# A change to a kernel

A Trainium2 kernel in raw Bass. Each change is traced through the code before it is run; then its result is given, and at the end why.

## The inputs

From the reference program:

~~~python
D_MODEL = 1024
BATCH = 1
SEQ = 256
DEPTH = 2
N_MIXERS = 4
PLE_DIM = 256
EPS = 1e-6
DSA_PATTERNS = ((128, 1), (512, 4), (2048, 16))
DSA_GROUPS = len(DSA_PATTERNS)
DSA_HEADS = 8
DSA_HEAD_DIM = D_MODEL // DSA_HEADS
DSA_IN = DSA_GROUPS * 3 * DSA_HEADS * DSA_HEAD_DIM
MLA_HEADS = D_MODEL // 64
MLA_Q_LORA = D_MODEL // 4
MLA_KV_LORA = D_MODEL // 8
MLA_NOPE = 64
MLA_ROPE = 32
MLA_V = 64
MLA_IN = MLA_Q_LORA + MLA_KV_LORA + MLA_ROPE
MLA_THETA = 10000.0
Q_BLOCK = 128
RET_HEADS = D_MODEL // 256
RET_QK = 256
RET_V = 512
RET_IN = RET_HEADS * (2 * RET_QK + 2 * RET_V)
RET_CHUNK = 128
RET_THETA = 10000.0
SSD_D_INNER = 2 * D_MODEL
SSD_HEAD_DIM = 64
SSD_HEADS = SSD_D_INNER // SSD_HEAD_DIM
SSD_GROUPS = 4
SSD_HEADS_PER_GROUP = SSD_HEADS // SSD_GROUPS
SSD_STATE = 128
SSD_CONV = 4
SSD_CONV_DIM = SSD_D_INNER + 2 * SSD_GROUPS * SSD_STATE
SSD_IN = SSD_D_INNER + SSD_CONV_DIM + SSD_HEADS
SSD_CHUNK = 128
MOE_GROUPS = 4
MOE_EXPERTS_PER_GROUP = 8
~~~

The reference program's inputs, by name, type and shape:

~~~text
x: float32 [1, 256, 1024]
p: float32 [2, 1, 256, 256]
norm_mix: float32 [2, 1024]
norm_moe: float32 [2, 1024]
norm_ple: float32 [2, 1024]
norm_final: float32 [1024]
dsa_w_in: float32 [1024, 9216]
dsa_w_out: float32 [1024, 1024]
mla_w_in: float32 [1024, 416]
mla_q_norm: float32 [256]
mla_w_qb: float32 [256, 1536]
mla_kv_norm: float32 [128]
mla_w_kvb: float32 [128, 2048]
mla_w_out: float32 [1024, 1024]
ret_w_in: float32 [1024, 6144]
ret_gn_w: float32 [2048]
ret_w_out: float32 [2048, 1024]
ssd_w_in: float32 [1024, 5152]
ssd_conv_w: float32 [4, 3072]
ssd_conv_b: float32 [3072]
ssd_dt_bias: float32 [32]
ssd_A_log: float32 [32]
ssd_D: float32 [32]
ssd_norm_w: float32 [2048]
ssd_w_out: float32 [2048, 1024]
moe_w_group: float32 [2, 1024, 4]
moe_b_group: float32 [2, 4]
moe_w_expert: float32 [2, 1024, 32]
moe_b_expert: float32 [2, 32]
moe_w_gate: float32 [2, 32, 1024, 512]
moe_w_up: float32 [2, 32, 1024, 512]
moe_w_down: float32 [2, 32, 512, 1024]
ple_w: float32 [2, 256, 1024]
ple_w_gate: float32 [2, 1024, 1024]
~~~

## The kernel

This version passes the check below. Parts that the changes do not touch are left out, as marked.

~~~python
from contextlib import ExitStack
import numpy as np
import concourse.bass as bass
from concourse import mybir
F32 = mybir.dt.float32
F32R = mybir.dt.float32r
I32 = mybir.dt.int32
U32 = mybir.dt.uint32
ALU = mybir.AluOpType
ACT = mybir.ActivationFunctionType
AX = mybir.AxisListType
P = 128
T = 256
TC = T // P
D = 1024
KD = D // P
# ... lines 17 to 26 left out
MH, NOPE, ROPE, MV = 16, 64, 32, 64
TURN_BANK = (2, 7, 2, 7, 0, 1, 7, 7)
QK = NOPE + ROPE
QL, KVL = 256, 128
MLA_IN = QL + KVL + ROPE
MLA_SCALE = QK ** -0.5
HALF = ROPE // 2
NG, EPG, NE, FF = 4, 8, 32, 512
# ... lines 35 to 66 left out
class Tiles:
# ... lines 68 to 103 left out
    def used(t):
        if t < Tiles.MOE[0]:
            return ("mix_out", TC) if t == Tiles.DSA_OUT else ("low_mixed", 1)
        if Tiles.MLA <= t < Tiles.MLA_OUT:
            return ("lat_ready", "q_ready", "mv_ready")[t - Tiles.MLA], TC
# ... lines 109 to 119 left out
C_GID = C_EID + NE
C_COS = C_GID + NE
C_SIN = C_COS + TC * HALF
C_END = C_SIN + TC * HALF
# ... lines 124 to 130 left out
def shape_constants():
# ... lines 132 to 144 left out
    inv = 10000.0 ** (-np.arange(HALF, dtype=np.float32) / HALF)
    ang = (np.arange(T, dtype=np.float32)[:, None] * inv.astype(np.float32)).reshape(TC, P, HALF).transpose(1, 0, 2)
    c[:, C_COS:C_COS + TC * HALF] = np.cos(ang).reshape(P, -1)
    c[:, C_SIN:C_SIN + TC * HALF] = np.sin(ang).reshape(P, -1)
    return c
def distance_table():
    token = CLASSES * (np.arange(T) % (T // CLASSES)) + np.arange(T) // (T // CLASSES)
    d = np.zeros((P, TC, 4 * P), np.float32)
    for c in range(TC):
        own = slice(c * P, (c + 1) * P)
# ... lines 155 to 167 left out
        self.base, self.before, self.per = it * per, self.n, per
# ... lines 169 to 171 left out
def build(nc, x, out, consts, distances, gains, routers, rows, p_t, dsa_w_in, dsa_w_out, mla_w_in, mla_w_qb,
          mla_w_kvb, mla_w_out, moe_w_gate, moe_w_up, moe_w_down, ple_w, ple_w_gate):
    ctx = ExitStack()
    with ctx:
        def sb(name, shape, dt=F32):
            return ctx.enter_context(nc.sbuf_tensor(name, shape, dt))
        sems = {}
        def S(name):
            if name not in sems:
                sems[name] = ctx.enter_context(nc.semaphore(name))
            return sems[name]
# ... lines 183 to 185 left out
        def one_pass(name, base, at, *dims):
            return nc.alloc_sbuf_tensor_at(name, [P, *dims], F32R, offset=base + 4 * at)[(slice(None),) * (1 + len(dims))]
# ... lines 188 to 191 left out
        cst = sb("cst", [P, C_END])
# ... lines 193 to 198 left out
        ps = ctx.enter_context(nc.psum_tensor("ps", [P, 8, 512], F32))
        ident = cst[:, C_ID:C_ID + P]
        def part(ap, at, *dims):
            n = 1
            for d in dims:
                n *= d
            v = ap[:, at:at + n]
            if len(dims) == 2:
                v = v.rearrange("p (a b) -> p a b", b=dims[1])
            elif len(dims) == 3:
                v = v.rearrange("p (a b c) -> p a b c", b=dims[1], c=dims[2])
            return v
        def scratch(at, *dims):
            return part(scr, at, *dims)
# ... lines 213 to 231 left out
        w_qk = [[part(ring_flat, qk_at(par, g), KD, 2 * DH) for g in range(GROUPS)] for par in range(2)]
        w_v = [part(ring_flat, v_at(par), KD, GROUPS * DH) for par in range(2)]
# ... lines 234 to 243 left out
        hT_lo = one_pass("hT_lo", hT_at, 0, KD, T)
        assert hT_at == hs_at + 4 * KD * T
        a_hT = one_pass("a_hT", hs_at, 0, 2, KD, T)
        a_hT_hi, a_hT_lo = a_hT[:, 0, :, :], a_hT[:, 1, :, :]
        m_qT = scratch(0, MH, T)
        m_kT = scratch(4096, MH, T)
        m_q = scratch(8192, TC, MH * QK)
        m_pT = [scratch(8192, 2, 384), scratch(8960, 2, 384)]
        m_o = scratch(9728, KD, T)
        m_lat = scratch(11264, TC, MLA_IN)
        m_kr = scratch(12096, TC, QK)
        hs_flat = hs[:, :, :, :].rearrange("p c k t -> p (c k t)")
        m_qlT = part(hs_flat, 0, QL // P, T)
        m_kvT = hs_flat[:, 512:512 + T]
        m_ql_hi = one_pass("m_ql_hi", hs_at, 1536, QL // P, T)
        m_ql_lo = one_pass("m_ql_lo", hs_at, 0, QL // P, T)
        w_q_hi = one_pass("w_q_hi", scr_at, 0, QL // P, MH * QK)
        w_q_lo = one_pass("w_q_lo", ring_at, SLOT * Tiles.slot(Tiles.MLA + 1), QL // P, MH * QK)
        m_s = [scratch(11776, 2, 384), part(hs_flat, 768, 2, 384), part(hs_flat, 0, 2, 384)]
# ... lines 263 to 269 stand in the diff
        aside = [[scratch(3328, 2, D), scratch(9224, 1, D), scratch(10248, 1, D)],
                 [scratch(256, 2, D), scratch(11272, 1, D), scratch(6528, 1, D)]]
        e_wide = scratch(0, KD, 512)
        e_wide_d = scratch(0, FF // P, D)
        e_y = scratch(4352, D)
        e_iota = scratch(5376, NSLOT)
        e_wt = [scratch(6528 + T * a, TC, P) for a in range(2)]
        e_sc = scratch(7552, T)
        e_last = scratch(1792, T)
        e_sc_q = scratch(2048, T)
        e_sil = scratch(7808, P)
        e_h = scratch(7936, P)
        e_hT = scratch(8064, P)
        r_lg = scratch(8192, TC, NR)
        r_em = scratch(8264, TC, NE)
        r_m0 = scratch(8328, TC, NE)
        r_m1 = scratch(8392, TC, NE)
        r_m = scratch(8456, TC, NE)
        r_wo = scratch(8520, TC, NE)
# ... lines 289 to 302 left out
        ss = part(small, 0, TC, 2)
# ... lines 304 to 307 left out
        m_ss = part(small, 224, TC, 3)
        m_rs = part(small, 230, TC, 3)
        m_eps = small[:, 236:238]
        m_mx = part(small, 20, 2, 2)
        m_nmx = [part(small, 200 + 4 * j, 2, 2) for j in range(3)]
        m_den = [part(small, 212 + 4 * j, 2, 2) for j in range(3)]
        gp8 = part(small, 40, TC, 8)
        gm8 = part(small, 56, TC, 8)
        ev8 = part(small, 72, TC, 8)
# ... lines 317 to 320 left out
        ef = part(small, 98, TC, 2)
        dif = small[:, 102:104]
        rr = part(small, 104, TC, 2)
        fits = part(small, 108, TC, 2)
        wgt = part(small, 112, TC, 2)
        wov = part(small, 116, TC, 2)
        slot_of = part(small, 120, TC, 2)
        cmax = small[:, 124:125]
        w_in = part(small, 128, TC, 2)
# ... lines 330 to 332 left out
        gi8 = part(small_u, 0, TC, 8)
        ei8 = part(small_u, 16, TC, 8)
        def bank(b, *dims):
            v = ps[:, b, :]
            return v if not dims else part(v, 0, *dims)
# ... lines 338 to 352 left out
        def _(sp):
# ... lines 354 to 377 left out
            sp.dma_start(cst[:, C_ID:C_LOW], consts[:, C_ID:C_LOW]).then_inc(S("ident_in"), 16)
# ... lines 379 to 400 left out
            def load_experts(l):
# ... lines 402 to 405 left out
                if l == 0:
                    sp.wait_ge(S("s_ready"), HEADS)
                    load_aside(l, 1, 0, slice(0, 2))
                    sp.wait_ge(S("s_taken"), HEADS)
                    load_aside(l, 0, 1, slice(2, 3))
                    sp.wait_ge(S("o_ready"), HEADS)
                    load_aside(l, 0, 0, slice(0, 2))
                else:
                    sp.wait_ge(S("m_s_ready"), MH // 2)
                    load_aside(l, 0, 0, slice(0, 2))
                    load_aside(l, 1, 0, slice(0, 2))
                    load_aside(l, 1, 2, slice(3, 4))
# ... lines 418 to 422 left out
                if l == 1:
                    load_aside(l, 0, 1, slice(2, 3))
                load_aside(l, 0, 2, slice(3, 4))
                load_expert_tile(l, late[1])
                load_aside(l, 1, 1, slice(2, 3))
                if l == 0:
                    load_aside(l, 1, 2, slice(3, 4))
# ... lines 430 to 463 left out
            load(Tiles.MLA + 1, mla_w_qb.rearrange("(k p) n -> p k n", p=P), QL // P, MH * QK)
            load(Tiles.MLA + 2, mla_w_kvb.rearrange("(k p) n -> p k n", p=P), 1, MH * (NOPE + MV))
# ... lines 466 to 468 left out
            load_overflow(1)
            load_ple(1)
            for c in range(TC):
                for n in range(2):
                    if c == 1 and n == 0:
                        sp.wait_ge(S("final_a"), 1)
                    else:
                        sp.wait_ge(S("final_d"), 2 * c + n + 1 - c)
                    sp.dma_start(out[0, c * P:(c + 1) * P, 512 * n:512 * n + 512], x_sb[:, c, 512 * n:512 * n + 512]
                                 ).then_inc(S("stored"), 16)
            sp.wait_ge(S("stored"), 32 * TC)
        @block.gpsimd
        def _(pool):
            pool.memset(warm, 0.0).then_inc(S("fills"), 1)
            pool.dma_start(wts[:, :], gains).then_inc(S("wts_in"), 16)
            pool.memset(gp8, -BIG).then_inc(S("fills"), 1)
            pool.memset(ones, 1.0).then_inc(S("fills"), 1)
            pool.wait_ge(landed_dsa[GROUPS], dsa_fills(0, 0, GROUPS))
            pool.dma_start(cst[:, C_LOW:C_END], consts[:, C_LOW:C_END]).then_inc(S("cst_in"), 16)
# ... lines 488 to 506 stand in the diff
                pool.dma_start(r_w, routers[l].rearrange("p (k n) -> p k n", k=KD)).then_inc(S("router_in"), 16)
                pool.wait_ge(S("router_in"), 16 * (l + 1))
                pool.wait_ge(S("wts_in"), 16)
                pool.tensor_tensor(r_w, r_w, part(wts, W_ROUTER + KD * l, KD).unsqueeze(2).to_broadcast([P, KD, NR]),
                                   ALU.mult).then_inc(S("router_ready"), 1)
                if l == 1:
                    turn_queries()
                if l == 0:
                    pool.wait_ge(S("o_ready"), HEADS)
                else:
                    pool.wait_ge(S("m_o_ready"), MH // 2)
                pool.dma_start(e_pT, p_t[l].rearrange("(k p) t -> p k t", p=P)).then_inc(S("pT_in"), 16)
                pool.wait_ge(S("mix_out"), 4 * (l + 1))
                pool.iota(e_iota, [[1, NSLOT]], base=1, channel_multiplier=0,
                          allow_small_or_imprecise_dtypes=True).then_inc(S("iota_ready"), 1)
                if l == 1:
                    pool.wait_ge(S("down_ready"), NE + ASIDE[1] // 3 + 1)
                    pool.dma_start(f_gain, rows[0:1, 2 * NR:2 * NR + D].partition_broadcast(P)
                                   ).then_inc(S("f_gain_in"), 16)
# ... lines 526 to 534 left out
        def _(act):
# ... lines 536 to 553 left out
            def take_turned(u, c):
                act.wait_ge(S("hT_turned"), 4 * (1, 3, 4)[u] + 2 * c + 2)
                act.copy(hT[:, 4:8, c * P:(c + 1) * P], bank(5 + 2 * c, 4, P)).then_inc(S("xT_copied_a"), 1)
            def copy_back(l, c):
                for n in range(2):
                    act.wait_ge(S("x_added"), 8 * l + 2 * c + n + 1)
                    ins = act.copy(bank(2 * c + n), x_sb[:, c, 512 * n:512 * n + 512])
# ... lines 561 to 582 left out
            def high_qk(h, g, par, first=False):
# ... lines 584 to 588 left out
                act.copy(w_qk_hi[(GROUPS * par + g) % 2], w_qk[par][g]).then_inc(S("w_qk_high"), 1)
            def high_v(h, par, first=False):
# ... lines 591 to 593 left out
                act.copy(w_v_hi, w_v[par]).then_inc(S("w_v_high"), 1)
# ... lines 595 to 599 left out
            def copy_pT(h):
                act.wait_ge(S("pT_ready"), TC * h + 1)
                act.copy(a_pT[:, 0:4, :], bank(5, 4, P)).then_inc(S("pT_copied_a"), 1)
            def copy_o(h):
                act.wait_ge(S("o_ready"), h + 1)
                act.copy(a_o[:, bass.ds(h, 1), :].rearrange("p h (i r) -> p (h i) r", r=CLASSES),
                         in_order(bank(7)[:, 0:T])).then_inc(S("o_copied"), 1)
            def step(h_att, h_proj, buf, first=False, last=False):
# ... lines 608 to 613 left out
                else:
                    act.wait_ge(S("qk_ready"), 2 * (GROUPS * h_proj + 2))
                    wait_tile(act, Tiles.DSA_OUT)
                    act.copy(w_out_hi[0], tile(Tiles.DSA_OUT, KD, 512)).then_inc(S("w_out_high"), 1)
                    wait_tile(act, Tiles.DSA_OUT + 1)
                    w_out = tile(Tiles.DSA_OUT + 1, KD, 512)
                    act.copy(w_out_hi[1][:, 0:KD // 2, :], w_out[:, 0:KD // 2, :])
                if last:
                    act.wait_ge(S("qk_ready"), 2 * (GROUPS * h_proj + GROUPS))
                    act.copy(w_out_hi[1][:, KD // 2:KD, :], w_out[:, KD // 2:KD, :]).then_inc(S("w_out_high"), 1)
# ... lines 624 to 626 left out
                if last:
                    act.wait_ge(S("o_copied"), HEADS - 1)
                    act.copy(a_o_hi[:, 0:HEADS - 1, :], a_o[:, 0:HEADS - 1, :]).then_inc(S("o_high"), 1)
# ... lines 630 to 645 left out
            def high_hT(c, b):
                act.wait_ge(S("hT_ready"), 2 * c + b + 1)
                blocks = slice(4 * b, 4 * b + 4)
                return act.copy(by_chunk(a_hT_hi[:, blocks, :], c), by_chunk(a_hT0[:, blocks, :], c))
# ... lines 650 to 668 left out
            act.copy(a_o_hi[:, HEADS - 1, :].rearrange("p (i r) -> p i r", r=CLASSES), in_order(bank(7)[:, 0:T])
                     ).then_inc(S("o_high"), 1)
            def experts(l):
# ... lines 672 to 679 left out
                with act.Fori(0, ITERS) as it:
                    for i in range(BODY):
# ... lines 682 to 684 left out
                        if i % GE == GE - 1:
                            act.wait_ge(S("sc_ready"), NGRP * l + (BODY // GE) * it + i // GE + 1)
                            for q in (2, 3):
                                act.copy(e_sc_q[CW * q:CW * q + CW, :], e_sc[P - CW:P, :])
                            act.wait_ge(S("down_ready"), e + 1)
                            act.copy(e_last[2 * CW:P, :], bank(6)[2 * CW:P, 0:T]).then_inc(S("y_copied_a"), 1)
# ... lines 691 to 695 left out
                        for q in (2, 3):
                            ins = act.copy(e_y[CW * (i % GE):CW * (i % GE) + CW, T * q:T * q + T],
                                           bank(6)[CW * q:CW * q + CW, 0:T])
                        ins.then_inc(S("y_copied_a"), 1)
                        if i == GE:
                            act.wait_ge(S("pw_ready"), ITERS * l + it + 1)
                            act.copy(p_w[:, :, bass.ds(T * it, T)], bank(7, TC, T)).then_inc(S("pw_copied"), 1)
# ... lines 703 to 711 left out
            def high_queries(n):
# ... lines 713 to 716 left out
                cols = slice(512 * n, 512 * n + 512)
                act.copy(w_q_hi[:, :, cols], tile(Tiles.MLA + 1, QL // P, MH * QK)[:, :, cols]).then_inc(S("w_qk_high"), 1)
            def ple(l):
                i = 3 * l + 2
                gain = part(wts, W_GAIN + i * KD, KD)
# ... lines 722 to 727 left out
                def take_x(c):
                    act.wait_ge(S("scattered" if c else "scattered_0"), ((NGRP + 1) if c else 2 * NGRP) * (l + 1))
                    act.copy(x_sb[:, c, 512:D], bank(2 * c + 1)).then_inc(S("y_taken_a"), 1)
# ... lines 731 to 737 left out
                for c in range(TC):
                    for b in range(2):
                        act.wait_ge(S("hT_turned"), 4 * i + 2 * c + b + 1)
                        act.copy(hT_hi[:, c, 4 * b:4 * b + 4, :], bank(4 + 2 * c + b, 4, P)).then_inc(S("hT_high"), 1)
# ... lines 742 to 750 left out
                if l == 0:
                    wait_tile(act, Tiles.MLA)
                    in_gain = part(wts, W_GAIN + 3 * KD, KD)
# ... lines 754 to 796 left out
                act.activation(x_sb[:, 1, 0:512], p_w[:, 1, 0:512], ACT.Copy, scale=rstd[:, 1:2]).then_inc(S("final_a"), 1)
            table(ACT.Sqrt)
            norm_aside(0, 0)
            copy_back(0, 0)
            second_norm_first_layer()
            copy_back(0, 1)
            experts(0)
            ple(0)
            for c in range(TC):
                act.wait_ge(S("lat_ready"), c + 1)
                for j, (a, b) in enumerate(((0, QL), (QL, QL + KVL))):
                    ins = act.activation(p_w[:, c, a:b], bank(c)[:, a:b], ACT.Square, accum_out=m_ss[:, c, j:j + 1])
                ins.then_inc(S("lat_sq"), 1)
                act.wait_ge(S("var_ready"), TC * 3 + c + 1)
                act.activation(m_rs[:, c, :], m_ss[:, c, :], ACT.Sqrt).then_inc(S("root_ready"), 1)
                act.wait_ge(S("lnT_copied"), 3 * c + 1)
                cols = slice(c * P, (c + 1) * P)
                act.copy(m_ql_hi[:, :, cols], m_qlT[:, :, cols]).then_inc(S("q_high"), 1)
            act.wait_ge(S("lnT_copied"), 3 * TC)
# ... lines 816 to 822 stand in the diff
            def m_exps(j):
                act.wait_ge(S("m_nmx"), j + 1)
                for h2 in range(2):
                    for c, (a, b) in enumerate(((0, P), (P, 3 * P))):
                        ins = act.activation(m_s[j % 3][:, h2, a:b], m_s[j % 3][:, h2, a:b], ACT.Exp,
                                             bias=m_nmx[j % 3][:, c, h2:h2 + 1], scale=MLA_SCALE,
                                             accum_out=m_den[j % 3][:, c, h2:h2 + 1])
                ins.then_inc(S("m_exp"), 1)
            def m_copy_o(j):
                act.wait_ge(S("m_o_ready"), j + 1)
                act.copy(m_o[:, j, :], bank(4)[:, 0:T]).then_inc(S("m_o_copied"), 1)
            table(ACT.Exp)
            act.wait_ge(S("q_rot_p"), 2)
            def take_queries(j):
                act.wait_ge(S("qT_ready"), j + 1)
                act.copy(m_qT[0:QK, 2 * j:2 * j + 2, :], bank(TURN_BANK[j], 2, T)[0:QK, :, :]).then_inc(S("qT_copied_a"), 1)
            take_queries(1)
            act.wait_ge(S("mv_ready"), 1)
# ... lines 841 to 846 stand in the diff
            for j in range(MH // 2):
                act.wait_ge(S("m_pT_ready"), j + 1)
                act.copy(m_pT[j % 2][:, 1, :], bank(3)[:, 0:384]).then_inc(S("m_pT_copied_a"), 1)
                if j >= 1:
                    m_copy_o(j - 1)
                if j == 2:
                    take_queries(7)
                if j + 2 < MH // 2:
                    m_exps(j + 2)
            m_copy_o(MH // 2 - 1)
            table(ACT.Sqrt)
            for c in range(TC):
                norm_aside(1, c)
            experts(1)
            ple(1)
        @block.vector
        def _(dve):
            link = Link(dve, S("dve_link"))
            def square(i, c):
# ... lines 866 to 884 left out
            def gains_on(i, c):
                if i == 0:
                    dve.wait_ge(S("wts_in"), 16)
                gain = part(wts, W_GAIN + i * KD, KD)
                for b in range(2):
                    dve.wait_ge(S("hT_turned"), 4 * i + 2 * c + b + 1)
                    if i == 0:
                        dve.tensor_tensor(by_class(a_hT0[:, 4 * b:4 * b + 4, :], c),
                                          bank(4 + 2 * c + b, 4, P).rearrange("p k (i r) -> p k r i", r=CLASSES),
                                          gain[:, 4 * b:4 * b + 4].unsqueeze(2).unsqueeze(3).to_broadcast(
                                              [P, 4, CLASSES, P // CLASSES]), ALU.mult).then_inc(S("hT_ready"), 1)
                    else:
                        dve.tensor_tensor(hT[:, 4 * b:4 * b + 4, c * P:(c + 1) * P], bank(4 + 2 * c + b, 4, P),
                                          gain[:, 4 * b:4 * b + 4].unsqueeze(2).to_broadcast([P, 4, P]),
# ... lines 899 to 902 left out
            def low_qk(h, g, par):
                dve.wait_ge(S("w_qk_high"), GROUPS * h + g)
                dve.tensor_tensor(w_qk_lo[par][g], w_qk[par][g],
                                  w_qk_hi[(GROUPS * par + g) % 2].bitcast(F32), ALU.subtract).then_inc(S("w_qk_low"), 1)
            def low_v(h, par):
                dve.wait_ge(S("w_v_high"), h + 1)
                dve.tensor_tensor(w_v_lo[par], w_v[par], w_v_hi.bitcast(F32),
                                  ALU.subtract).then_inc(S("w_v_low"), 1)
# ... lines 911 to 925 left out
            def softmax_head(h):
                dve.wait_ge(S("s_ready"), h + 1)
                for g in range(GROUPS):
                    slope = cst[:, bass.ds(C_SLOPE + GROUPS * h + g, 1)]
                    cols = slice(SEEN_AT[g], SEEN_AT[g] + SEEN[g])
# ... lines 931 to 946 left out
            def step(h_att, h_proj, buf, first=False, last=False):
# ... lines 948 to 960 left out
                else:
                    for n in range(2):
# ... lines 963 to 965 left out
                        dve.tensor_tensor(w_out_lo[n], tile(Tiles.DSA_OUT + n, KD, 512), w_out_hi[n].bitcast(F32),
                                          ALU.subtract).then_inc(S("w_out_low"), 1)
                    dve.wait_ge(S("o_high"), 1)
                    dve.tensor_tensor(a_o_lo[:, 0:HEADS - 1, :], a_o[:, 0:HEADS - 1, :],
                                      a_o_hi[:, 0:HEADS - 1, :].bitcast(F32), ALU.subtract).then_inc(S("o_low"), 1)
# ... lines 971 to 979 left out
            for c in range(TC):
                dve.wait_ge(S("hT_high"), c + 1)
                for b in range(2):
                    blocks = slice(4 * b, 4 * b + 4)
                    ins = dve.tensor_tensor(by_chunk(a_hT_lo[:, blocks, :], c), by_chunk(a_hT0[:, blocks, :], c),
                                            by_chunk(a_hT_hi[:, blocks, :].bitcast(F32), c), ALU.subtract)
# ... lines 986 to 1011 left out
            dve.tensor_tensor(a_o_lo[:, HEADS - 1, :].rearrange("p (i r) -> p i r", r=CLASSES), in_order(bank(7)[:, 0:T]),
                              last, ALU.subtract).then_inc(S("o_low"), 1)
# ... lines 1014 to 1040 left out
            def choose(c):
                link(dve.tensor_scalar(r_em[:, c, :], cst[:, C_GID:C_GID + NE], gif[:, c:c + 1], BIG,
# ... lines 1043 to 1048 left out
                for a, m in enumerate((r_m0, r_m1)):
                    ins = dve.tensor_scalar(m[:, c, :], cst[:, C_EID:C_EID + NE], ef[:, c, a:a + 1], None, ALU.is_equal)
# ... lines 1051 to 1073 left out
            def weigh_choices(l):
# ... lines 1075 to 1080 left out
                link(dve.tensor_tensor(wov, w_in, wgt, ALU.subtract))
# ... lines 1082 to 1089 left out
            def overflow_rows(l):
# ... lines 1091 to 1094 left out
                gain = part(wts, W_ROUTER + KD * l, KD)
                dve.tensor_tensor(hT[:, :, :], hT[:, :, :], gain.unsqueeze(2).to_broadcast([P, KD, T]), ALU.mult).then_inc(S(f"o_x{l}"), 1)
            def take_gathered(l, grp, half, buf, src=bank(7, 4, P)):
                gain = part(wts, W_GAIN + (3 * l + 1) * KD, KD)
                dve.wait_ge(S("gathered"), (2 * (NGRP + 1)) * l + 2 * grp + half + 1)
                dve.tensor_tensor(e_xT[buf][:, 4 * half:4 * half + 4, :], src,
                                  gain[:, 4 * half:4 * half + 4].unsqueeze(2).to_broadcast([P, 4, P]),
                                  ALU.mult).then_inc(S("xT_ready"), 1)
            def experts(l):
# ... lines 1104 to 1125 left out
                dve.tensor_tensor(dif, ev8[:, :, 1], ev8[:, :, 0], ALU.subtract).then_inc(S("dif_ready"), 1)
                place(l, 1)
                for half in range(2):
                    take_gathered(l, 0, half, 0, bank(7 if half else 4, 4, P))
# ... lines 1130 to 1194 left out
            def ple(l, finish):
                i = 3 * l + 2
                gain = part(wts, W_GAIN + i * KD, KD)
                def low_gate(n, ks):
                    for k in ks:
                        dve.wait_ge(S("g_high"), 2 * KD * l + KD * n + k + 1)
                        dve.scalar_tensor_tensor(out=g_lo[l][n][:, k, :], in0=tile(Tiles.PLE[l] + n, KD, 512)[:, k, :],
                                                 scalar=gain[:, k:k + 1], in1=g_hi[n][:, k, :].bitcast(F32),
                                                 op0=ALU.mult, op1=ALU.subtract).then_inc(S("g_low"), 1)
# ... lines 1204 to 1208 left out
                for c in range(TC):
                    for b in range(2):
                        dve.wait_ge(S("hT_high"), TC + 2 * TC * l + 2 * c + b + 1)
                        dve.tensor_tensor(hT_lo[:, 4 * b:4 * b + 4, c * P:(c + 1) * P], bank(4 + 2 * c + b, 4, P),
                                          hT_hi[:, c, 4 * b:4 * b + 4, :].bitcast(F32),
                                          ALU.subtract).then_inc(S("hT_low"), 1)
                low_gate(0, range(KD))
                for c in range(TC):
                    dve.wait_ge(S("y_taken_a"), TC * l + c + 1)
                    dve.wait_ge(S("hT_low"), TC + 2 * TC * l + 2 * c + 2)
                    dve.tensor_tensor_reduce(out=ps[:, 4 + 2 * c:6 + 2 * c, :].rearrange("p a b -> p (a b)"),
# ... lines 1220 to 1264 left out
            def add_part(l, h):
                cols = slice(512 + PART * h, 512 + PART * h + PART)
# ... lines 1267 to 1272 left out
            cos = part(cst, C_COS, TC, HALF)
            sin = part(cst, C_SIN, TC, HALF)
            qg, kvg = part(wts, W_QG, QL // P), wts[:, W_KVG:W_KVG + 1]
            def low_queries(n):
                dve.wait_ge(S("w_qk_high"), GROUPS * HEADS + n)
                cols = slice(512 * n, 512 * n + 512)
                dve.tensor_tensor(w_q_lo[:, :, cols], tile(Tiles.MLA + 1, QL // P, MH * QK)[:, :, cols],
                                  w_q_hi[:, :, cols].bitcast(F32), ALU.subtract).then_inc(S("w_qk_low"), 1)
            def lat_norm(c):
# ... lines 1282 to 1301 left out
                k1, k2 = m_kx[:, c, 0:HALF], m_kx[:, c, HALF:ROPE]
                t, kr = m_t[c], m_kr[:, c, :]
                cc, sn = cos[:, c, :], sin[:, c, :]
                dve.memset(kr[:, 0:NOPE], 0.0)
                dve.tensor_tensor(t[0], k1, cc, ALU.mult)
                dve.tensor_tensor(t[1], k2, sn, ALU.mult)
                dve.tensor_tensor(t[2], k1, sn, ALU.mult)
                link(dve.tensor_tensor(t[3], k2, cc, ALU.mult))
                dve.tensor_tensor(kr[:, NOPE:NOPE + HALF], t[0], t[1], ALU.subtract)
                dve.tensor_tensor(kr[:, NOPE + HALF:QK], t[2], t[3], ALU.add).then_inc(S("kr_ready"), 1)
            def lat_gains(c):
                dve.wait_ge(S("lnT"), c + 1)
                cols = slice(c * P, (c + 1) * P)
                dve.tensor_tensor(m_qlT[:, :, cols], bank(2, 2, T)[:, :, cols],
                                  qg.unsqueeze(2).to_broadcast([P, 2, P]), ALU.mult).then_inc(S("lnT_copied"), 1)
                dve.tensor_scalar(m_kvT[:, cols], bank(3)[:, cols], kvg, None, ALU.mult).then_inc(S("lnT_copied"), 1)
                dve.wait_ge(S("q_high"), c + 1)
                dve.tensor_tensor(m_ql_lo[:, :, cols], m_qlT[:, :, cols], m_ql_hi[:, :, cols].bitcast(F32),
                                  ALU.subtract).then_inc(S("lnT_copied"), 1)
                if c == 0:
                    low_queries(2)
            for c in range(TC):
                lat_norm(c)
                lat_gains(c)
            dve.wait_ge(S("q_ready"), 1)
            dve.tensor_copy(m_q[:, 0, :], ps[:, 4:7, :].rearrange("p a b -> p (a b)")).then_inc(S("q_copied_d"), 1)
            dve.wait_ge(S("q_copied_d"), 1)
            qh = m_q[:, 0, :].rearrange("p (h n) -> p h n", n=QK)
            q1, q2 = qh[:, :, NOPE:NOPE + HALF], qh[:, :, NOPE + HALF:QK]
            cb = cos[:, 0, :].unsqueeze(1).to_broadcast([P, MH, HALF])
            sn = sin[:, 0, :].unsqueeze(1).to_broadcast([P, MH, HALF])
            t = m_rope
            dve.tensor_tensor(t[0], q1, cb, ALU.mult)
            dve.tensor_tensor(t[1], q2, sn, ALU.mult)
            dve.tensor_tensor(t[2], q1, sn, ALU.mult)
# ... lines 1337 to 1342 stand in the diff
                                ).then_inc(S("kb_copied"), 1)
            causal = cst[:, C_CAUSAL:C_CAUSAL + 384].unsqueeze(1).to_broadcast([P, 2, 384])
            def m_scores(j):
                dve.wait_ge(S("m_s_ready"), j + 1)
                dve.tensor_tensor(m_s[j % 3], ps[:, 5:7, 0:384], causal, ALU.add).then_inc(S("s_taken"), 1)
                dve.wait_ge(S("s_taken"), HEADS + j + 1)
                dve.tensor_reduce(m_mx[:, 0, :], m_s[j % 3][:, :, 0:P], AX.X, ALU.max)
                link(dve.tensor_reduce(m_mx[:, 1, :], m_s[j % 3][:, :, P:3 * P], AX.X, ALU.max))
                dve.tensor_scalar(m_nmx[j % 3], m_mx, -MLA_SCALE, None, ALU.mult).then_inc(S("m_nmx"), 1)
            def m_probs(j):
                dve.wait_ge(S("m_exp"), j + 1)
                link(dve.reciprocal(m_den[j % 3], m_den[j % 3]))
                for h2 in range(2):
                    for c, (a, b) in enumerate(((0, P), (P, 3 * P))):
                        ins = dve.tensor_scalar(m_s[j % 3][:, h2, a:b], m_s[j % 3][:, h2, a:b],
                                                m_den[j % 3][:, c, h2:h2 + 1], None, ALU.mult)
                ins.then_inc(S("m_p"), 1)
            def take_queries(j):
                dve.wait_ge(S("qT_ready"), j + 1)
                dve.tensor_copy(m_qT[0:QK, 2 * j:2 * j + 2, :], bank(TURN_BANK[j], 2, T)[0:QK, :, :]
                                ).then_inc(S("qT_copied_d"), 1)
            dve.wait_ge(S("q_rot_p"), 2)
            take_queries(0)
            m_scores(0)
# ... lines 1367 to 1374 stand in the diff
                    m_scores(j + 2)
                if j + 1 < MH // 2:
                    m_probs(j + 1)
                dve.wait_ge(S("m_pT_ready"), j + 1)
                dve.tensor_copy(m_pT[j % 2][:, 0, :], bank(2)[:, 0:384]).then_inc(S("m_pT_copied_d"), 1)
            experts(1)
            def finish_last(c):
                if c == 0:
                    wait_x(dve, 6, 0, 1)
                    dve.wait_ge(S("f_gain_in"), 16)
                for n in range(c, 2):
                    half = x_sb[:, c, 512 * n:512 * n + 512]
                    dve.scalar_tensor_tensor(out=half, in0=half, scalar=rstd[:, c:c + 1], in1=f_gain[:, 512 * n:512 * n + 512],
                                             op0=ALU.mult, op1=ALU.mult).then_inc(S("final_d"), 1)
            ple(1, finish_last)
        @block.tensor
        def _(pe):
            def turn_rows(i, c):
                if i == 0 and c == 0:
# ... lines 1394 to 1409 left out
            def project_qk(h, g, buf, first=False):
                pe.wait_ge(S("w_qk_low"), GROUPS * h + g)
                hi, lo = w_qk_hi[(GROUPS * buf + g) % 2], w_qk_lo[buf][g]
                for which in range(2):
# ... lines 1414 to 1421 left out
                    cols = slice(which * DH, (which + 1) * DH)
# ... lines 1423 to 1428 left out
            def project_v(h, buf):
                pe.wait_ge(S("w_v_low"), h + 1)
                lo = w_v_lo[buf]
                for c in range(TC):
                    pe.wait_ge(S("qk_copied"), 2 * GROUPS * h + 4 + c)
                    rows = slice(c * P, (c + 1) * P)
# ... lines 1435 to 1438 left out
            def scores(h, buf, first=False):
# ... lines 1440 to 1442 left out
                for c in range(TC):
                    own = slice(c * P, (c + 1) * P)
# ... lines 1445 to 1527 left out
            def mix_part(l, c, n, ks, last=True):
                rows = slice(c * P, (c + 1) * P)
                for k in ks:
                    if l == 0:
                        mm = three_pass(bank(mix_bank(l, c, n)), a_o_hi[:, k, rows], a_o_lo[:, k, rows], w_out_hi[n][:, k, :],
                                        w_out_lo[n][:, k, :], k == 0, k == KD - 1)
                    else:
                        mm = pe.matmul(bank(mix_bank(l, c, n)), m_o[:, k, rows], tile(Tiles.MLA_OUT + n, KD, 512)[:, k, :],
                                       start=(k == 0), stop=(k == KD - 1))
                if last:
                    mm.then_inc(S("mix_out"), 1)
# ... lines 1539 to 1554 left out
            mix_part(0, 0, 0, range(KD - 1), last=False)
            pe.wait_ge(S("s_taken"), HEADS)
            mix_part(0, 1, 0, range(BESIDE), last=False)
            turn(HEADS - 1)
            mix_part(0, 1, 0, range(BESIDE, 2 * BESIDE), last=False)
            weigh(HEADS - 1, 1)
            mix_part(0, 1, 0, range(2 * BESIDE, KD - 1), last=False)
# ... lines 1562 to 1564 left out
            def gather(l, grp, half):
                for k in range(4):
                    for c in range(TC):
                        mm = pe.matmul(bank(7)[:, k * P:(k + 1) * P], hs[:, c, 4 * half + k, :],
                                       e_oneh[:, c, :], start=(c == 0), stop=(c == TC - 1))
                mm.then_inc(S("gathered"), 1)
            def gather_first(c, half):
                for k in range(4):
                    mm = pe.matmul(bank(7 if half else 4)[:, k * P:(k + 1) * P], hs[:, c, 4 * half + k, :],
# ... lines 1574 to 1576 left out
            def experts(l):
                i = 3 * l + 1
                low = cst[:, C_LOW:C_LOW + P]
                all_ones = ones.to_broadcast([P, P])
# ... lines 1581 to 1603 left out
                if l == 0:
                    for c in range(TC):
                        mix_part(l, c, 0, [KD - 1])
                    mix_low(0, range(BESIDE, KD))
                    mix_low(1, range(KD)).then_inc(S("low_mixed"), 1)
                    mix_high(0, range(KD))
                    mix_high(1, range(4))
                    turn_added(0)
                    mix_high(1, range(4, 7))
                    logits(0)
                    mix_high(1, range(7, KD))
                    pe.matmul(bank(5), ident, cst[:, 0:512], start=True, stop=True)
                    turn_added(1)
                    pe.matmul(bank(5)[:, 0:T], ident, cst[:, 0:T], start=True, stop=True)
                    ranks(0)
                else:
                    for n in range(2):
                        mix_part(l, 0, n, [KD - 1])
                    mix_part(l, 1, 0, range(BESIDE, KD))
                    turn_added(0)
# ... lines 1624 to 1631 stand in the diff
                logits(1)
                pe.wait_ge(S("oneh_first"), TC * l + 1)
                scaled(0)
                gather_first(0, 1)
                if l == 1:
                    seed(1, 0)
                    seed(1, 1).then_inc(S("scattered"), 1)
                else:
                    for _ in range(2):
                        pe.matmul(bank(5), ident, cst[:, 0:512], start=True, stop=True)
                ranks(1)
                gather_first(0, 0)
                pe.wait_ge(S("oneh_first"), TC * (l + 1))
                scaled(1)
                for half in range(2):
                    gather_first(1, half).then_inc(S("gathered"), 1)
                pe.wait_ge(S("scattered"), (NGRP + 1) * l + 1)
                xt0 = 2 * (NGRP + 1) * l
                def wait_weights(it, i, j):
# ... lines 1651 to 1663 left out
                def scatter_first(grp, c):
                    rows = slice(0, P - CW)
# ... lines 1666 to 1670 left out
                def scatter_last(grp):
                    for n, (q, c) in enumerate(((0, 0), (2, 0), (1, 1), (3, 1), (1, 0), (3, 0), (0, 1), (2, 1))):
                        rows = slice(CW * q, CW * q + CW)
# ... lines 1674 to 1680 left out
                def keep_awake(n):
                    for _ in range(n):
                        pe.matmul(bank(6), ident, cst[:, 0:512], start=True, stop=True)
                def expert(it, i):
# ... lines 1685 to 1740 left out
                    if i == BODY - 1:
                        pe.matmul(bank(5)[:, 0:P], ident, cst[:, 0:P], start=True, stop=True)
# ... lines 1743 to 1753 left out
                with pe.If(count > CAP):
                    pe.wait_ge(S(f"o_x{l}"), 2)
                    with pe.Fori(0, NE) as e:
                        with pe.Fori(0, 2) as j:
                            pe.wait_ge(S(f"o_landed{l}"), 16 * (3 * e + j + 1))
                            for c in range(TC):
                                dst = ps[:, bass.ds(2 * j + 4 + c, 1), :].rearrange("p o n -> p (o n)")
# ... lines 1761 to 1765 left out
                        for c in range(TC):
# ... lines 1767 to 1771 left out
                            with pe.Fori(0, 2) as n:
                                pe.wait_ge(S(f"o_hT{l}"), TC * e + c + 1)
                                dst = ps[:, bass.ds(2 * c + n, 1), :].rearrange("p o n -> p (o n)")
# ... lines 1775 to 1778 left out
            def ple(l):
                i = 3 * l + 2
                pe.matmul(bank(5)[:, 0:T], ident, cst[:, 0:T], start=True, stop=True)
# ... lines 1782 to 1789 left out
                def gate_part(h):
                    if h == 1:
                        pe.wait_ge(S("sig_ready"), GATES * l + 2)
                    cols = slice(PART * h, PART * h + PART)
# ... lines 1794 to 1838 left out
            def turn_latents(c):
                cols = slice(c * P, (c + 1) * P)
# ... lines 1841 to 1845 left out
                pe.transpose(bank(3)[0:QK, T + c * P:T + (c + 1) * P], m_kr[:, c, :], ident).then_inc(S("lnT"), 1)
            def project_q(c, ns):
# ... lines 1848 to 1858 left out
                if 2 in ns:
                    mm.then_inc(S("q_ready"), 1)
# ... lines 1861 to 1875 left out
            latents(1, range(5))
            turn_latents(0)
            latents(1, range(5, KD))
            wait_tile(pe, Tiles.MLA + 1)
            project_q(0, range(2))
            turn_latents(1)
            project_q(0, range(2, 3))
            project_q(1, range(3))
            pe.wait_ge(S("kr_spread"), 1)
            wait_tile(pe, Tiles.MLA + 2)
            kvb = tile(Tiles.MLA + 2, MH, NOPE + MV)
            def value_half(c, n):
                return pe.matmul(bank((0 if c == 0 else 3) + n), m_kvT[:, c * P:(c + 1) * P],
                                 kvb[:, 8 * n:8 * n + 8, NOPE:NOPE + MV], start=True, stop=True)
            for j in range(MH // 2):
                if j >= 2:
                    pe.wait_ge(S("k_copied"), j - 1)
                    pe.wait_ge(S("kb_copied"), j - 1)
                for h2 in range(2):
# ... lines 1895 to 1906 stand in the diff
                for h2 in range(2):
                    q, k = m_qT[0:QK, 2 * j + h2, :], m_kT[0:QK, 2 * j + h2, :]
                    b = 5 + h2
                    pe.matmul(bank(b)[:, 0:P], q[:, 0:P], k[:, 0:P], start=True, stop=True)
                    mm = pe.matmul(bank(b)[:, P:3 * P], q[:, P:T], k, start=True, stop=True)
                mm.then_inc(S("m_s_ready"), 1)
            def turn_queries(j):
                for h2 in range(2):
                    for c in range(TC):
# ... lines 1916 to 1928 stand in the diff
            pe.wait_ge(S("qT_copied_a"), 1)
            turn_queries(3)
            m_scores(1)
# ... lines 1932 to 1937 stand in the diff
            turn_queries(6)
            pe.wait_ge(S("qT_copied_d"), 2)
            def m_turn(j):
                pe.wait_ge(S("m_p"), j + 1)
                if j >= 1:
                    pe.wait_ge(S("m_pT_copied_a"), j)
                    pe.wait_ge(S("m_pT_copied_d"), j)
                for h2 in range(2):
                    for b in range(3):
                        mm = pe.transpose(bank(2 + h2)[:, b * P:(b + 1) * P], m_s[j % 3][:, h2, b * P:(b + 1) * P], ident)
                mm.then_inc(S("m_pT_ready"), 1)
            def m_weigh(j):
                pe.wait_ge(S("m_pT_copied_a"), j + 1)
                pe.wait_ge(S("m_pT_copied_d"), j + 1)
                if j >= 1:
                    pe.wait_ge(S("m_o_copied"), j)
                for b, (q, k, start, stop) in enumerate(((0, 0, True, True), (1, 0, True, False), (1, 1, False, True))):
                    for h2 in range(2):
                        mm = pe.matmul(bank(4)[MV * h2:MV * h2 + MV, q * P:(q + 1) * P],
                                       m_v[:, k, MV * (2 * j + h2):MV * (2 * j + h2) + MV],
                                       m_pT[j % 2][:, h2, b * P:(b + 1) * P], start=start, stop=stop)
                mm.then_inc(S("m_o_ready"), 1)
            def mix_early(c, k):
                if c == 0:
                    pe.wait_ge(S("m_o_copied"), k + 1)
                for n in range(2):
                    mix_part(1, c, n, [k], last=False)
            for n in range(2):
                wait_tile(pe, Tiles.MLA_OUT + n)
            for j in range(MH // 2 - 1):
                if j == 1:
                    pe.wait_ge(S("qT_copied_a"), 4)
                    turn_queries(7)
                if j == 2:
                    pe.wait_ge(S("qT_copied_d"), 3)
                if j + 2 < MH // 2:
                    if j == 3:
                        pe.wait_ge(S("qT_copied_a"), 3)
                    if j == 5:
# ... lines 1977 to 1983 stand in the diff
                    mix_early(0, j - 2)
                if j == MH // 2 - 2:
                    pe.wait_ge(S("s_taken"), HEADS + MH // 2)
                    mix_early(1, 0)
                m_turn(j)
                if j >= 1:
                    m_weigh(j - 1)
            m_turn(MH // 2 - 1)
            mix_early(0, MH // 2 - 3)
            m_weigh(MH // 2 - 2)
            for k in range(1, BESIDE):
                mix_early(1, k)
            m_weigh(MH // 2 - 1)
            mix_early(0, MH // 2 - 2)
            pe.wait_ge(S("m_o_copied"), MH // 2)
            experts(1)
            ple(1)
def kernel(**inputs):
    import concourse.bacc as bacc
# ... lines 2003 to 2029 left out
~~~

## The check

Each version is built for the chip and then run in the instruction-level simulator with its race detector on. The run must end, and the outputs must be finite and agree with the reference within bounds. A version can fail by a data race, a semaphore race, a deadlock, NaN or inf, wrong values, a read of memory that it has not written, or a refusal by the build. The simulator fills memory that was never written with NaN and refuses most reads of bytes that still belong to an earlier tile.

## Change 1, to the kernel above

~~~diff
--- before.py
+++ after.py
@@ -263,7 +263,7 @@
         m_rope_k = scratch(12288, 8, HALF)
         m_kx = scratch(12416, TC, ROPE)
         m_rope = [scratch(11264 + T * j, MH, HALF) for j in range(4)]
-        m_rope_1 = [scratch(T * j, MH, HALF) for j in range(4)]
+        m_rope_1 = [scratch(11264 + T // 2 * j, MH // 2, HALF) for j in range(4)]
         m_v = hT[:, :, :].rearrange("p k t -> p (k t)").rearrange("p (c n) -> p c n", c=TC)
         e_oneh = scratch(0, TC, P)
         e_xT = [scratch(2304, KD, P), scratch(3328, KD, P)]
@@ -488,19 +488,23 @@
             pool.dma_start(a_dist, distances.rearrange("p (c n) -> p c n", c=TC)).then_inc(S("cst_in"), 16)
             pool.dma_start(r_b, rows[0:1, 0:2 * NR].partition_broadcast(P)).then_inc(S("cst_in"), 16)
             def turn_queries():
-                pool.wait_ge(S("q_copied_a"), 1)
+                pool.wait_ge(S("q_rot"), 1)
                 qh = m_q[:, 1, :].rearrange("p (h n) -> p h n", n=QK)
-                q1, q2 = qh[:, :, NOPE:NOPE + HALF], qh[:, :, NOPE + HALF:QK]
-                cb = part(cst, C_COS, TC, HALF)[:, 1, :].unsqueeze(1).to_broadcast([P, MH, HALF])
-                sn = part(cst, C_SIN, TC, HALF)[:, 1, :].unsqueeze(1).to_broadcast([P, MH, HALF])
-                t = m_rope_1
-                pool.tensor_tensor(t[0], q1, cb, ALU.mult)
-                pool.tensor_tensor(t[1], q2, sn, ALU.mult)
-                pool.tensor_tensor(t[2], q1, sn, ALU.mult)
-                pool.tensor_tensor(t[3], q2, cb, ALU.mult).then_inc(S("q_rot_p"), 1)
-                pool.wait_ge(S("q_rot_p"), 1)
-                pool.tensor_tensor(q1, t[0], t[1], ALU.subtract)
-                pool.tensor_tensor(q2, t[2], t[3], ALU.add).then_inc(S("q_rot_p"), 1)
+                t, half = m_rope_1, MH // 2
+                cb = part(cst, C_COS, TC, HALF)[:, 1, :].unsqueeze(1).to_broadcast([P, half, HALF])
+                sn = part(cst, C_SIN, TC, HALF)[:, 1, :].unsqueeze(1).to_broadcast([P, half, HALF])
+                for u in range(2):
+                    pool.wait_ge(S("q_copied_a" if u == 0 else "q_copied_d"), u + 1)
+                    heads = slice(half * u, half * u + half)
+                    q1, q2 = qh[:, heads, NOPE:NOPE + HALF], qh[:, heads, NOPE + HALF:QK]
+                    pool.tensor_tensor(t[0], q1, cb, ALU.mult)
+                    pool.tensor_tensor(t[1], q2, sn, ALU.mult)
+                    pool.tensor_tensor(t[2], q1, sn, ALU.mult)
+                    pool.tensor_tensor(t[3], q2, cb, ALU.mult).then_inc(S("q_rot_p"), 1)
+                    pool.wait_ge(S("q_rot_p"), 2 * u + 1)
+                    pool.tensor_tensor(q1, t[0], t[1], ALU.subtract)
+                    pool.tensor_tensor(q2, t[2], t[3], ALU.add).then_inc(S("q_rot_p"), 1)
+                    pool.wait_ge(S("q_rot_p"), 2 * u + 2)
             for l in range(2):
                 if l == 1:
                     pool.wait_ge(S("logits_ready"), TC)
@@ -816,7 +820,8 @@
             act.copy(m_kT[NOPE:QK, :, :], bank(3)[NOPE:QK, T:2 * T].unsqueeze(1).to_broadcast([ROPE, MH, T])
                      ).then_inc(S("kr_spread"), 1)
             act.wait_ge(S("q_ready"), 2)
-            act.copy(m_q[:, 1, :], ps[:, 0:3, :].rearrange("p a b -> p (a b)")).then_inc(S("q_copied_a"), 1)
+            q_half = MH * QK // 2
+            act.copy(m_q[:, 1, 0:q_half], ps[:, 0:3, :].rearrange("p a b -> p (a b)")[:, 0:q_half]).then_inc(S("q_copied_a"), 1)
             for j in range(MH // 2):
                 act.wait_ge(S("k_ready"), j + 1)
                 act.copy(m_kT[0:NOPE, 2 * j, :], bank(3 + 4 * (j % 2))[0:NOPE, 0:T]).then_inc(S("k_copied"), 1)
@@ -841,6 +846,8 @@
             act.copy(m_v[:, 0, :], ps[:, 0:2, :].rearrange("p a b -> p (a b)")).then_inc(S("mv_copied_a"), 1)
             take_queries(3)
             m_exps(0)
+            act.wait_ge(S("mv_ready"), 2)
+            act.copy(m_v[:, 1, :], ps[:, 3:5, :].rearrange("p a b -> p (a b)")).then_inc(S("mv_copied_a"), 1)
             m_exps(1)
             take_queries(5)
             take_queries(6)
@@ -1337,6 +1344,9 @@
             link(dve.tensor_tensor(t[3], q2, cb, ALU.mult))
             dve.tensor_tensor(q1, t[0], t[1], ALU.subtract)
             dve.tensor_tensor(q2, t[2], t[3], ALU.add).then_inc(S("q_rot"), 1)
+            q_half = MH * QK // 2
+            dve.wait_ge(S("q_ready"), 2)
+            dve.tensor_copy(m_q[:, 1, q_half:], ps[:, 0:3, :].rearrange("p a b -> p (a b)")[:, q_half:]).then_inc(S("q_copied_d"), 1)
             for j in range(MH // 2):
                 dve.wait_ge(S("k_ready"), j + 1)
                 dve.tensor_copy(m_kT[0:NOPE, 2 * j + 1, :], bank(3 + 4 * (j % 2))[NOPE:2 * NOPE, 0:T]
@@ -1367,8 +1377,6 @@
             take_queries(2)
             m_scores(1)
             m_probs(0)
-            dve.wait_ge(S("mv_ready"), 2)
-            dve.tensor_copy(m_v[:, 1, :], ps[:, 3:5, :].rearrange("p a b -> p (a b)")).then_inc(S("mv_copied"), 1)
             take_queries(4)
             for j in range(MH // 2):
                 if j + 2 < MH // 2:
@@ -1624,8 +1632,8 @@
                     mix_part(l, 1, 1, [BESIDE], last=False)
                     logits(0)
                     mix_part(l, 1, 1, range(BESIDE + 1, KD - 1), last=False)
+                    mix_part(l, 1, 1, [KD - 1])
                     ranks(0)
-                    mix_part(l, 1, 1, [KD - 1])
                     seed(0, 0)
                     turn_added(1)
                     seed(0, 1)
@@ -1895,12 +1903,10 @@
                     mm = pe.matmul(bank(3 + 4 * (j % 2))[NOPE * h2:NOPE * h2 + NOPE, 0:T],
                                    kvb[:, 2 * j + h2, 0:NOPE], m_kvT, start=True, stop=True)
                 mm.then_inc(S("k_ready"), 1)
-                if j in (1, 3):
-                    if j == 1:
-                        pe.wait_ge(S("q_copied_a"), 1)
-                    mm = value_half(0, j // 2)
-                    if j == 3:
-                        mm.then_inc(S("mv_ready"), 1)
+                if j == 1:
+                    pe.wait_ge(S("q_copied_a"), 1)
+                    pe.wait_ge(S("q_copied_d"), 2)
+                    value_half(0, 0)
             def m_scores(j):
                 if j >= 1:
                     pe.wait_ge(S("s_taken"), HEADS + j)
@@ -1916,13 +1922,13 @@
                         mm = pe.transpose(bank(TURN_BANK[j], 2, T)[0:QK, h2, c * P:(c + 1) * P],
                                           m_q[:, c, QK * (2 * j + h2):QK * (2 * j + h2) + QK], ident)
                 mm.then_inc(S("qT_ready"), 1)
-            pe.wait_ge(S("q_copied_a"), 1)
             pe.wait_ge(S("q_rot"), 1)
             pe.wait_ge(S("q_rot_p"), 2)
+            turn_queries(0)
             pe.wait_ge(S("k_copied"), MH // 2)
             pe.wait_ge(S("kb_copied"), MH // 2)
-            turn_queries(0)
             turn_queries(1)
+            value_half(0, 1).then_inc(S("mv_ready"), 1)
             pe.wait_ge(S("qT_copied_d"), 1)
             m_scores(0)
             turn_queries(2)
@@ -1932,6 +1938,7 @@
             value_half(1, 0)
             value_half(1, 1).then_inc(S("mv_ready"), 1)
             pe.wait_ge(S("mv_copied_a"), 1)
+            pe.wait_ge(S("q_rot_p"), 4)
             turn_queries(4)
             turn_queries(5)
             pe.wait_ge(S("qT_copied_a"), 2)
@@ -1977,7 +1984,7 @@
                         pe.wait_ge(S("qT_copied_a"), 5)
                     m_scores(j + 2)
                 if j == 0:
-                    pe.wait_ge(S("mv_copied"), 1)
+                    pe.wait_ge(S("mv_copied_a"), 2)
                 if j == 2:
                     pe.wait_ge(S("qT_copied_a"), 3)
                 if j >= 2:
~~~

### Trace

1. Hunks in order.
 - `m_rope_1` moves from scratch 0 to 11264 + 128j, 8 heads each.
 - Pool `turn_queries` runs in two halves of 8 heads. It waits on `q_rot`, `q_copied_a` and `q_copied_d`; `q_rot_p` now reaches 4.
 - ScalarE copies only columns 0:768 of chunk 1's queries from `ps[:, 0:3]`.
 - ScalarE takes over the copy of banks 3 and 4 into `m_v[:, 1]`, so `mv_copied_a` reaches 2.
 - VectorE copies columns 768:1536 from `ps[:, 0:3]`, so `q_copied_d` reaches 2.
 - VectorE loses its `m_v[:, 1]` copy and `mv_copied`.
 - TensorE closes `mix_part(l, 1, 1, [KD - 1])` before `ranks(0)`.
 - TensorE keeps `value_half(0, 0)` at j = 1, behind two waits.
 - `turn_queries(0)` moves ahead of the `k_copied` waits, and `value_half(0, 1)` comes after `turn_queries(1)`.
 - `q_rot_p >= 4` is waited before `turn_queries(4)`, and `mv_copied_a >= 2` replaces `mv_copied`.

2. `m_rope_1`: each piece is 8 × 16 = 128 words, so the four cover 11264..11776. `m_rope` covers 11264..12288, so its first two pieces share these words. Can Pool overwrite them while VectorE still reads? Pool starts with `pool.wait_ge(S("q_rot"), 1)`, raised by VectorE's last rotation add, after the subtract in a strict FIFO. `m_lat` (11264..12096) was already overwritten by `m_rope` before `q_rot`. `m_s[0]` starts at 11776, exactly at the end. `m_o` covers 9728..11776 and its blocks 6 and 7 overlap, but they are written after `m_o_ready` 7, far behind TensorE's `q_rot_p >= 4`. `aside[1][1]` at 11272 is loaded after `m_s_ready` 8, also behind that wait. The move closes.

3. Pool by hand.
 - u = 0 waits `q_copied_a` 1 and takes heads 0..7, which are columns 0:768, exactly ScalarE's part. Products raise `q_rot_p` to 1 and the add to 2.
 - The trailing wait is for 2.
 - u = 1 waits `q_copied_d` 2, takes heads 8..15, waits 3, ends at 4.
 
 Reuse of `t` is behind the wait for 2. Only Pool raises the semaphore, so the waits for 2 and 4 elsewhere are unambiguous. Operands are SBUF on GpSimd, which is legal, and each core stays in its own partitions.

4. `q_copied_d`: VectorE's chunk 0 copy makes it 1, and its own wait for 1 follows. The new copy makes it 2, after `q_ready` 2. The destination, 9728 + 768 to 11264, is disjoint from heads 0..7, which Pool may be rotating.

5. Deadlock at j = 1: TensorE issues k for j = 0 and 1, then waits `q_copied_a` 1 and `q_copied_d` 2. Both copies precede the `k_ready` loops on their engines and need only `q_ready` 2, raised earlier, plus VectorE's own rotation. No cycle.

6. PSUM reuse: `value_half(0, 0)` writes bank 0, `turn_queries(0)` bank 2, `value_half(0, 1)` bank 1. Every reader of banks 0 to 2 has been waited for at j = 1. `turn_queries(0)` reads heads 0 and 1 behind `q_rot` 1 and `q_rot_p` 2; pairs 0 to 3 use heads 0..7 only, and pair 4 waits for 4. Bank 7 for `turn_queries(1)` is still behind `k_copied` 8 and `kb_copied` 8. These close.

7. `m_v`: ScalarE waits `mv_ready` 1 and copies banks 0 and 1, raising `mv_copied_a` to 1 before turns into 0 and 1. After `m_exps(0)` it waits `mv_ready` 2 and copies banks 3 and 4, making 2. TensorE waits 2 at j = 0, before `m_turn(0)` writes banks 2 and 3 and before `m_weigh(0)` writes bank 4. `m_exps(0)` needs `m_nmx` 1, hence `m_s_ready` 1, which TensorE issues before `mv_ready` 2, so nothing circles. No printed line still waits on `mv_copied`.

8. The two query copies, seen as PSUM accesses. ScalarE reads flat columns 0:768 of banks 0..2: bank 0 whole, bank 1 columns 0:256. VectorE reads 768:1536: bank 1 columns 256:512, bank 2 whole. Both take all 128 partitions, so all four quadrants of bank 1 are shared. Is one ordered after the other?
 - ScalarE: `act.wait_ge(S("q_ready"), 2)` and then the copy, raising `q_copied_a`.
 - VectorE: `dve.wait_ge(S("q_ready"), 2)` and then `dve.tensor_copy(m_q[:, 1, q_half:], ...)`. It does not wait on `q_copied_a`.
 - ScalarE does not wait on `q_copied_d` or `q_rot` before its copy.
 
 Both are released by the same increment. VectorE may arrive later, after its rotation, but no wait makes it so. The PSUM page of the Trainium skill states that two engines in one bank and quadrant at once collide, reads against reads included and disjoint columns included; it raises an error and returns wrong data.

9. Does another split in this code share a bank that way? The k copies use one bank, but ScalarE takes partitions 0:64 and VectorE 64:128, different quadrants, which the skill says is allowed. `m_pT` uses bank 3 against bank 2. The low gate copies wait on `hT_high` first. The new split is at a head boundary that falls mid-bank, in the same quadrants, without a wait.

10. The `mix_part` and `ranks(0)` swap: order of `mix_out` increments stays the same, and `m_o_copied` 8 is waited before `experts(1)`. The group closes earlier than before, and `ranks` and `mix_bank` are not printed. No fault follows from the printed lines.

11. Weighing: bounds, semaphore counts, scratch reuse and deadlock all close. What remains is bank 1, read by ScalarE and VectorE with nothing between them after `q_ready` 2. It is unordered on every schedule, though an actual overlap depends on timing, and a detector that ignores read pairs would let it through. The forecast is a PSUM bank conflict reported at the two halves of the chunk 1 query copy.

Verdict before the run: it fails with a data race (chance of passing: 30 in 100).

### Result

The version failed with a data race.

~~~text
PsumBankConflict: PSUM bank conflict (core 0): Activation READ(ps) and the earlier DVE READ(ps) both use PSUM bank 1, partitions 0-31, and nothing orders them: the earlier instruction is DVE instruction #608 and engine Activation is only synchronized with DVE instructions through #600.
Prior Instruction I-2563 : DVE TensorCopy wait:S[q_ready]>=2 out=[dt.float32@scr_set+10496:[[13056, 128], [1, 768]]] in=[dt.float32@ps_set+768:[[4096, 128], [1, 768]]]  update:S[q_copied_d]++1
Current Instruction I-1263 : ACT TensorCopy wait:S[q_ready]>=2 out=[dt.float32@scr_set+9728:[[13056, 128], [1, 768]]] in=[dt.float32@ps_set:[[4096, 128], [1, 768]]]  update:S[q_copied_a]++1
~~~

## Trying a fix

Step 8 found this fault: `I-1263` (ScalarE, `ps` columns 0:768) and `I-2563` (VectorE, `#608`, columns 768:1536) both wait only for `q_ready` 2 and share bank 1. ScalarE is synchronized with VectorE only through `#600`. The repair tried here orders the copies; ScalarE goes first because Pool takes its half first.

~~~diff
--- before.py
+++ after.py
@@ -1347,4 +1347,5 @@
             q_half = MH * QK // 2
             dve.wait_ge(S("q_ready"), 2)
+            dve.wait_ge(S("q_copied_a"), 1)
             dve.tensor_copy(m_q[:, 1, q_half:], ps[:, 0:3, :].rearrange("p a b -> p (a b)")[:, q_half:]).then_inc(S("q_copied_d"), 1)
             for j in range(MH // 2):
~~~

ScalarE's copy raises `q_copied_a` on completion, so VectorE's read of bank 1 now follows it. That copy waits for `q_ready` 2 and for nothing VectorE does later, so no cycle arises, and no count changes. TensorE still waits for both copies before it reuses banks 0 to 2. The remaining risk is a fault that the conflict hid, in the moved `m_v` copy, the smaller `m_rope_1` or the earlier close of `mix_part` beside unprinted lines. Chance of passing: 86 in 100.

The patched version passed the check.

The run confirms that the added wait removes the reported conflict and that no further fault shows in the simulator; the patched version was not run on a chip. The patch cures the fault and keeps every hunk of the change. It gives up the overlap of the two query copies, VectorE's read of bank 2 included, which shared nothing. The mirrored wait, ScalarE on `q_copied_d` 2, would order the pair too.

## Why change 1 failed

The deciding rule stands on the PSUM page: two engines may not be in one bank and quadrant at once, reads against reads and disjoint columns included. In the passing kernel ScalarE alone copied chunk 1's queries out of these three banks, so no second engine read them after `q_ready` 2.

A chip can be harmed too: by the skill page an overlap raises `PSUM_COLLISION` and mostly returns wrong data to the readers. Whether the two reads overlap on a chip is not run.

The trace in hindsight. The forecast was right, and for the real cause, which step 8 decided. One sentence of step 9 is wrong, though nothing rests on it: `low_gate` waits on `g_high` and reads no PSUM, and the VectorE instruction that waits on `hT_high` before it reads a bank that ScalarE copied is the subtract into `hT_lo`. Step 10 rested on unprinted `ranks` and `mix_bank`. The result settles the doubt in step 11 about a detector "that ignores read pairs": this one reports them. The patched version keeps the other hunks and passes, which supports the closings of steps 2 to 7 and 10 in the simulator only.

To carry over. When a PSUM evacuation is split between ScalarE and VectorE, convert the split column to a bank number: a cut that is not a multiple of 512 fp32 leaves one bank read by both on the same quadrants, and needs a wait even though both only read.
